# A change to a kernel

A Trainium2 kernel in Tile for eight cores. Each change is traced through the code before it is run; then its result is given, and at the end why.

## The inputs

From the reference program:

~~~python
D_MODEL = 1024
BATCH = 1
SEQ = 256
DEPTH = 1
CHUNK = 64
Q_BLOCK = 128
EPS = 1e-6
N_HEADS = 16
N_KV_HEADS = 4
HEAD_DIM = 64
ROPE_DIM = HEAD_DIM // 4
ROPE_THETA = 500000.0
IDX_HEADS = 8
IDX_DIM = 64
TOPK_MAX = 256
SSD_D_INNER = 2 * D_MODEL
SSD_HEAD_DIM = 64
SSD_HEADS = SSD_D_INNER // SSD_HEAD_DIM
SSD_GROUPS = 4
SSD_STATE = 128
SSD_CONV = 4
SSD_XBC = SSD_D_INNER + 2 * SSD_GROUPS * SSD_STATE
N_EXPERT_GROUPS = 4
EXPERTS_PER_GROUP = 8
EXPERT_TOPK = 2
EXPERT_HIDDEN = 256
Q_W = N_HEADS * HEAD_DIM
KV_W = N_KV_HEADS * HEAD_DIM
IQ_W = IDX_HEADS * IDX_DIM
SPLITS = (Q_W, KV_W, KV_W, IQ_W, IDX_DIM, IDX_HEADS, SSD_D_INNER, SSD_XBC, SSD_HEADS, D_MODEL, D_MODEL)
IN_PROJ_W = sum(SPLITS)
kernel_name = "hybrid_dsa_ssd_hiermoe_block"
~~~

The reference program's inputs, by name, type and shape, before any split over the cores:

~~~text
x: bfloat16 [1, 256, 1024]
attn_norm: bfloat16 [1, 1024]
w_in: bfloat16 [1, 1024, 9320]
q_norm: bfloat16 [1, 64]
k_norm: bfloat16 [1, 64]
idx_k_norm: bfloat16 [1, 64]
conv_w: bfloat16 [1, 4, 3072]
conv_b: bfloat16 [1, 3072]
dt_bias: bfloat16 [1, 32]
a_log: bfloat16 [1, 32]
d_skip: bfloat16 [1, 32]
ssd_norm: bfloat16 [1, 2048]
w_attn_branch: bfloat16 [1, 1024, 1024]
w_ssd_branch: bfloat16 [1, 2048, 1024]
w_out: bfloat16 [1, 1024, 1024]
ffn_norm: bfloat16 [1, 1024]
w_route_group: bfloat16 [1, 1024, 4]
b_route_group: bfloat16 [1, 4]
w_route_expert: bfloat16 [1, 1024, 32]
b_route_expert: bfloat16 [1, 32]
w_gate: bfloat16 [1, 4, 8, 1024, 256]
w_up: bfloat16 [1, 4, 8, 1024, 256]
w_down: bfloat16 [1, 4, 8, 256, 1024]
~~~

## The kernel

This version passes the check below. Parts that the changes do not touch are left out, as marked.

~~~python
import numpy as np
import concourse.bass as bass
from concourse import mybir
from concourse.kernels.custom_comms import mesh
F32 = mybir.dt.float32
BF = mybir.dt.bfloat16
ACT = mybir.ActivationFunctionType
ALU = mybir.AluOpType
AX = mybir.AxisListType
G = [list(range(8))]
C8 = ("core_a", "core_b", "hbm")
NEG = -1.0e30
EPS = 1e-6
CAP = 80
def input_shard_spec():
    return {
        "w_attn_branch": (None, C8, None),
        "w_ssd_branch": (None, C8, None),
        "w_gate": (None, ("core_a", "core_b"), "hbm", None, None),
        "w_up": (None, ("core_a", "core_b"), "hbm", None, None),
        "w_down": (None, ("core_a", "core_b"), "hbm", None, None),
    }
def _tables():
# ... lines 24 to 50 left out
    slt = np.zeros((128, 64))
# ... lines 52 to 63 left out
    cs4 = np.stack([np.tile(cos_[:, own], (1, 1, 4)) for cos_ in (cos2, sin2)], 2)
# ... lines 65 to 71 left out
    return tab, adm8, cs4.reshape(128, 4096).astype(np.float32), tabb, pair.astype(np.float32), np.tile(np.arange(1, 257), (128, 1))
def kernel(tc, ins, outs):
    nc = tc.nc
    V, S, P, T, Q = nc.vector, nc.scalar, nc.gpsimd, nc.tensor, nc.sync
# ... lines 76 to 90 left out
    with tc.sbuf_pool(name="sb", bufs=1) as sb, tc.sbuf_pool(name="sp_", bufs=12) as sp_, tc.sbuf_pool(name="lp_", bufs=4) as lp_, tc.psum_pool(name="pp", bufs=8) as pp:
        def st(name, shape, dt=F32, tag=None):
            return sb.tile(shape, dt, name=name, tag=tag or name)
        def tm(name, shape, dt=F32):
            n = int(np.prod(shape[1:])) * (4 if dt == F32 else 2)
            assert n <= 2048
            return (lp_ if n > 1024 else sp_).tile(shape, dt, name=name, tag="x")
        def ps(name, dt=F32):
            return pp.tile([128, 512 if dt == F32 else 1024], dt, name=name, tag="b")
        S.preload_act_table_set("natural_log_exp_and_others")
        xt = st("xt", [128, 2, 1024], BF, tag="xt")
# ... lines 102 to 106 left out
        S.dma_start(out=gAb[:], in_=ins["attn_norm"][0].rearrange("(k p) -> p k", p=128))
        S.dma_start(out=tabb[:, 0:128], in_=tabb_d[:, 0:128])
        wi = ins["w_in"][0].rearrange("(k p) n -> p k n", p=128)
        def wload(name, off, n, tag=None):
            w = st(name, [128, 8, n], BF, tag=tag)
            Q.dma_start(out=w[:], in_=wi[:, :, bass.ds(off, n)])
            return w
        gB1 = st("gB1", [128, 3, 64], BF)
        S.dma_start(out=gB1[:, 0, :], in_=ins["idx_k_norm"][:, :].to_broadcast([128, 64]))
        wA = st("wA", [128, 8, 848], BF, tag="wA")
        w_i = wA
        Q.dma_start(out=wA[:, :, 512:584], in_=wi[:, :, 2048:2120])
        Q.dma_start(out=wA[:, :, 584:588], in_=wi[:, :, bass.ds(pid * 4 + 7240, 4)])
        Q.dma_start(out=wA[:, :, 0:512], in_=wi[:, :, 1536:2048])
        tab = st("tab", [128, tab_np.shape[1]])
        Q.dma_start(out=tab[:], in_=tab_d[:, :])
        w_B = wload("w_B", grp * 128 + 6216, 128)
        w_C = wload("w_C", grp * 128 + 6728, 128)
        Q.dma_start(out=wA[:, :, 588:716], in_=wi[:, :, bass.ds(pid * 128, 128)])
        Q.dma_start(out=wA[:, :, 716:780], in_=wi[:, :, bass.ds(grp * 64 + 1024, 64)])
        Q.dma_start(out=wA[:, :, 780:844], in_=wi[:, :, bass.ds(grp * 64 + 1280, 64)])
# ... lines 128 to 145 left out
        Q.dma_start(out=vec[0:8, :], in_=ins["ffn_norm"][0].rearrange("(k p) -> k p", p=128))
        Q.dma_start(out=gB1[:, 1, :], in_=ins["q_norm"][:, :].to_broadcast([128, 64]))
        Q.dma_start(out=gB1[:, 2, :], in_=ins["k_norm"][:, :].to_broadcast([128, 64]))
        w_x = wload("w_x", pid * 256 + 4168, 256)
        Q.dma_start(out=tabb[:, 128:960], in_=tabb_d[:, 128:960])
        w_z = wload("w_z", pid * 256 + 2120, 256)
        w_g = st("w_g", [128, 8, 2, 128], BF)
        Q.dma_start(out=w_g[:, :, 0, :], in_=wi[:, :, bass.ds(pid * 128 + 7272, 128)])
        Q.dma_start(out=w_g[:, :, 1, :], in_=wi[:, :, bass.ds(pid * 128 + 8296, 128)])
        wa = st("wa", [128, 1024], BF)
        Q.dma_start(out=wa[:], in_=ins["w_attn_branch"][0])
        ws = st("ws", [128, 2, 1024], BF)
        Q.dma_start(out=ws[:], in_=ins["w_ssd_branch"][0].rearrange("(i p) n -> p i n", p=128))
        pair = st("pair", [128, 128])
        Q.dma_start(out=pair[:], in_=pair_d[:, :])
        iob = st("iob", [128, 256], BF)
        Q.dma_start(out=iob[:], in_=iota_d[:, :])
# ... lines 163 to 175 left out
        def loads0():
            V.memset(wgu[:, :, :, 0, 0:1], 0.0)
            V.memset(wdA[:, 0:2, 0, 0:1], 0.0)
            Q.dma_start(out=rb[:, 0:4], in_=ins["b_route_group"][:, :].to_broadcast([32, 4]))
            Q.dma_start(out=rb[:, 4:36], in_=ins["b_route_expert"][:, :].to_broadcast([32, 32]))
            Q.dma_start(out=wrb[:, :, 0:4], in_=ins["w_route_group"][0].rearrange("(k p) n -> p k n", p=128))
            Q.dma_start(out=wrb[:, :, 4:36], in_=ins["w_route_expert"][0].rearrange("(k p) n -> p k n", p=128))
            for e in range(4):
                for w, nm in ((wg[e], "w_gate"), (wu[e], "w_up")):
                    Q.dma_start(out=w, in_=ins[nm][0, 0, e].rearrange("(k p) n -> p k n", p=128))
            load_d(0)
            load_d(1)
        def load_d(e):
            Q.dma_start(out=wd[e], in_=ins["w_down"][0, 0, e].rearrange("(k p) n -> p k n", p=128))
        def loads1():
            P.memset(wdA[:, 2:4, 0, 0:1], 0.0)
            load_d(2)
            load_d(3)
        def last_trigger():
            return next(i for i in reversed(nc.cur_bb.bb.instructions) if "RemoteDMABroadcast" in type(i).__name__)
        o = 0
        def tb(n):
            nonlocal o
            a = tab[:, o:o + n]; o += n
            return a
        ident, perm, c16, s16, u0, sel, mske, msko = [tb(n) for n in (128, 128, 32, 32, 256, 32, 8, 8)]
        tri = u0[:, 0:128]
        identb, neg2 = tabb[:, 0:128], tabb[:, 128:384]
        sel3 = tabb[0:96, 384:896]
        slt = tabb[:, 896:960]
# ... lines 206 to 213 left out
        def rpow(o_, i_, shape_ap):
            P.tensor_tensor(o_, i_, shape_ap, ALU.pow)
        ET = mybir.EngineType
        def projT(name, lhs):
            p_ = ps(name)
            for k in range(8):
                for hl in range(2):
                    T.matmul(p_[:, 0:256], lhsT=lhs(k), rhs=xhl[:, k, hl, :], start=(k == 0 and hl == 0), stop=(k == 7 and hl == 1))
            return p_
        def projN(p_, t, n, w):
            for k in range(8):
                for hl in range(2):
                    T.matmul(p_[:, 0:n], lhsT=xhl[:, k, hl, t * 128:(t + 1) * 128], rhs=w(k), start=(k == 0 and hl == 0), stop=(k == 7 and hl == 1))
        gA = st("gA", [128, 8])
        xhl = st("xhl", [128, 8, 2, 256], BF)
        xohl = st("xohl", [128, 8, 2, 32], BF)
        ss = st("ss", [128, 2])
        junk = st("junk", [128, 1024], BF)
        es = st("es", [128, 2])
        ms = st("ms", [128, 2])
        rstd = st("rstd", [128, 2])
        RS = st("RS", [128, 256])
        cc = c16.rearrange("p (t d) -> p t d", t=2)
        sn = s16.rearrange("p (t d) -> p t d", t=2)
        with tc.manual_schedule(engines={ET.PE, ET.Activation, ET.DVE}):
            V.tensor_copy(gA[:], gAb[:])
            for k2 in range(4):
                tp = ps("tp", BF)
                for kk in range(2):
                    for t in range(2):
                        k = 2 * k2 + kk
                        T.transpose(tp[:, kk * 256 + t * 128:kk * 256 + (t + 1) * 128], xt[:, t, k * 128:(k + 1) * 128], identb)
                for kk in range(2):
                    k = 2 * k2 + kk
                    S.activation(xhl[:, k, 0, :], tp[:, kk * 256:(kk + 1) * 256], ACT.Copy, scale=gA[:, k:k + 1])
                for kk in range(2):
                    k = 2 * k2 + kk
# ... lines 251 to 258 left out
            for t in range(2):
                S.activation(junk[:], xt[:, t, :], ACT.Square, accum_out=ss[:, t:t + 1])
                S.activation(A1[:, t, :], pi[t][:, 0:76], ACT.Copy)
            V.tensor_scalar(ms[:], ss[:], 1.0 / 1024, EPS, op0=ALU.mult, op1=ALU.add)
            V.tensor_scalar(es[:], ms[:], EPS, None, op0=ALU.mult)
            S.activation(rstd[:], ms[:], ACT.Ln)
            S.activation(rstd[:], rstd[:], ACT.Exp, scale=-0.5)
            iqp = ps("iqp")
            for j in range(4):
                for k in range(8):
                    for hl in range(2):
                        T.matmul(iqp[:, j * 32:(j + 1) * 32], lhsT=w_i[:, k, j * 128:(j + 1) * 128], rhs=xohl[:, k, hl, :], start=(k == 0 and hl == 0), stop=(k == 7 and hl == 1))
            iqs = st("iqs", [128, 128])
            iwp = ps("iwp")
# ... lines 273 to 278 left out
            V.reduce_sum(hs1[:], sq1_[:], axis=AX.X)
            V.scalar_tensor_tensor(hs1[:], hs1[:], 1.0 / 64, es[:], op0=ALU.mult, op1=ALU.add)
            S.activation(hs1[:], hs1[:], ACT.Ln)
            S.activation(hs1[:], hs1[:], ACT.Exp, scale=-0.5)
            S.activation(iqs[:], iqp[:, 0:128], ACT.Copy)
            gBi = st("gBi", [128, 64])
            V.tensor_copy(gBi[:], gB1[:, 0, :])
# ... lines 286 to 290 left out
            for j in range(2):
                V.tensor_tensor(r2_[:, :, j * 8:j * 8 + 8], A1[:, :, 8 - j * 8:16 - j * 8], sn[:, :, j * 8:j * 8 + 8], ALU.mult)
            V.tensor_tensor(A1[:, :, 0:16], r1_[:], r2_[:], ALU.add)
            iqpp = ps("iqpp")
            T.matmul(iqpp[:, 0:128], lhsT=perm, rhs=iqs[:], start=True, stop=True)
# ... lines 296 to 304 left out
            iqT = st("iqT", [128, 128])
            V.tensor_tensor(iqT[:], iqt1[:], iqt2[:], ALU.add)
            S.activation(RS[:], rsp[:, 0:256], ACT.Copy)
            pB = projT("xp", lambda k: w_B[:, k, :])
            ikT = st("ikT", [128, 256])
            tq = ps("tq")
            for t in range(2):
                for b in range(2):
                    T.matmul(tq[b * 64:(b + 1) * 64, t * 128:(t + 1) * 128], lhsT=A1[:, t, 0:64], rhs=ident, start=True, stop=True)
            S.activation(ikT[:], tq[:, 0:256], ACT.Copy)
            vp2 = ps("vp2", BF)
            for i in range(4):
                T.transpose(vp2[:, 16 * i:16 * i + 5], rw[:, i * 128:(i + 1) * 128], identb[0:5, 0:5])
            vvc = st("vvc", [128, 4, 5])
            iws = st("iws", [128, 2])
            iwj = st("iwj", [128, 8])
            wdg = st("wdg", [128, 2, 32])
            for a, mk in enumerate((mske, msko)):
                V.scalar_tensor_tensor(iwj[:], iwp[:, 0:8], 1.0, mk, op0=ALU.mult, op1=ALU.mult, accum_out=iws[:, a:a + 1])
            for a in range(2):
                V.tensor_scalar(wdg[:, a, :], sel, iws[:, a:a + 1], None, op0=ALU.mult)
            rel = st("rel", [128, 2, 256], tag="rel")
            for a in range(2):
                sp = ps("sp")
                T.matmul(sp[:, 0:256], lhsT=iqT[a * 64:(a + 1) * 64, :], rhs=ikT[a * 64:(a + 1) * 64, :], start=True, stop=True)
                S.activation(rel[:, a, :], sp[:, 0:256], ACT.Relu)
            V.tensor_copy(vvc[:], vp2[:, 0:64].rearrange("p (i j) -> p i j", i=4)[:, :, 0:5])
            xc = st("xc", [128, 4, 260], tag="xc")
            P.memset(xc[:, :, 0:3], 0.0)
            sc = st("sc", [128, 4, 256], tag="xt")
            acc = {}
            def cv0(i, p_):
                if p_ is None:
                    V.tensor_tensor(xc[:, i, 3:259], xc[:, i, 3:259], RS[:], ALU.mult)
                else:
                    V.tensor_tensor(xc[:, i, 3:259], p_[:, 0:256], RS[:], ALU.mult)
                acc[i] = tm(f"acc{i}", [128, 256])
                S.activation(acc[i][:], xc[:, i, 0:256], ACT.Identity, scale=vvc[:, i, 0:1], bias=vvc[:, i, 4:5])
            def cvj(i, j):
                V.scalar_tensor_tensor(acc[i][:], xc[:, i, j:j + 256], vvc[:, i, j:j + 1], acc[i][:], op0=ALU.mult, op1=ALU.add)
            def cvt(i):
                th = tm(f"th{i}", [128, 256])
                S.activation(th[:], acc[i][:], ACT.Tanh, scale=0.5)
                return th
            def cvs(i, th):
                V.scalar_tensor_tensor(sc[:, i, :], th[:], 1.0, acc[i][:], op0=ALU.add, op1=ALU.mult)
            dtv = st("dtv", [128, 2, 4])
            dtA = st("dtA", [128, 2, 4])
# ... lines 353 to 357 left out
            for t in range(2):
                V.scalar_tensor_tensor(dtb[:, t, :], A1[:, t, 72:76], rstd[:, t:t + 1], hvf[:, 0, :], op0=ALU.mult, op1=ALU.add)
            dab = st("dab", [128, 2, 4])
            V.tensor_scalar(dab[:], dtb[:], -1.0, None, op0=ALU.mult)
# ... lines 362 to 368 left out
            def cproj(ks):
                for k in ks:
                    for hl in range(2):
                        T.matmul(pC[:, 0:256], lhsT=w_C[:, k, :], rhs=xhl[:, k, hl, :], start=(k == 0 and hl == 0), stop=(k == 7 and hl == 1))
            cproj(range(4))
            scp = ps("scp")
            for a in range(2):
                T.matmul(scp[0:32, 0:256], lhsT=wdg[:, a, :], rhs=rel[:, a, :], start=a == 0, stop=a == 1)
            cproj(range(4, 8))
            cvj(2, 1)
# ... lines 379 to 381 left out
            wk = st("wk", [32, 256])
            V.tensor_tensor(wk[:], scp[0:32, 0:256], adm[:], ALU.add)
            m8 = st("m8", [32, 8])
            nac = st("nac", [128, 2, 4])
            def rnd(n=1):
                for _ in range(n):
                    V.max(m8[:], wk[:])
                    V.match_replace(wk[:], m8[:], wk[:], -3.0e38)
            V.max(m8[:], wk[:])
            cvs(2, th2)
            V.match_replace(wk[:], m8[:], wk[:], -3.0e38)
            V.scalar_tensor_tensor(dtv[:], dtb[:], 0.0, dab[:], op0=ALU.max, op1=ALU.add)
            V.scalar_tensor_tensor(dtA[:], dtv[:], -1.0, Aab[:].unsqueeze(1).to_broadcast([128, 2, 4]), op0=ALU.mult, op1=ALU.mult)
            V.tensor_scalar(dth[:], dtv[:], 0.5, None, op0=ALU.mult)
# ... lines 396 to 402 left out
            T.matmul(acp[:, 0:4], lhsT=tri, rhs=dtA[:, 0, :], start=True, stop=True)
            T.matmul(acp[:, 4:8], lhsT=ones[:], rhs=dtA[:, 0, :], start=True, stop=False)
            T.matmul(acp[:, 4:8], lhsT=tri, rhs=dtA[:, 1, :], start=False, stop=True)
            att = ps("att")
            T.matmul(att[0:4, 0:256], lhsT=dtA[:, 0, :], rhs=u0, start=True, stop=False)
            T.matmul(att[0:4, 128:256], lhsT=dtA[:, 1, :], rhs=tri, start=False, stop=True)
            a3 = st("a3", [96, 256], BF)
            P.memset(a3[:], 0.0)
            ar = st("ar", [4, 256])
            px = [projT("xp", lambda k: w_x[:, k, i * 128:(i + 1) * 128]) for i in range(2)]
            V.max(m8[:], wk[:])
            cv0(3, pC)
            V.match_replace(wk[:], m8[:], wk[:], -3.0e38)
            A = st("A", [128, 2, 3, 64], tag="A")
            VP = st("VP", [128, 2, 2, 128])
            P.memset(VP[:], 0.0)
            for t in range(2):
                S.activation(A[:, t].rearrange("p h d -> p (h d)"), pq[t][:, 0:192], ACT.Copy)
            sq = tm("sq", [128, 2, 3, 64])
            P.tensor_tensor(sq[:], A[:], A[:], ALU.mult)
            for t in range(2):
                for hh in range(2):
                    S.activation(VP[:, t, hh, hh * 64:hh * 64 + 64], pq[t][:, 192:256], ACT.Copy, scale=rstd[:, t:t + 1])
            S.activation(ar[:], att[0:4, 0:256], ACT.Copy)
            V.max(m8[:], wk[:])
            cvj(3, 1)
# ... lines 429 to 431 left out
            V.max(m8[:], wk[:])
            V.scalar_tensor_tensor(hr[:], hr[:], 1.0 / 64, es[:].unsqueeze(2).to_broadcast([128, 2, 3]), op0=ALU.mult, op1=ALU.add)
            V.match_replace(wk[:], m8[:], wk[:], -3.0e38)
            cvj(3, 2)
# ... lines 436 to 439 left out
            for i in range(2):
                S.activation(xc[:, i, 3:259], px[i][:, 0:256], ACT.Copy)
            V.max(m8[:], wk[:])
            cvs(3, th3)
# ... lines 444 to 446 left out
            MB = st("MB", [128, 2, 256], BF)
            mesh.tile_mesh_allgather_device(tc, MB[:], mb[:], "R (t p) k -> S (R p) t k", sizes={"t": 2}, replica_groups=G, stream="a")
            loads0()
            gB = st("gB", [128, 3, 64])
# ... lines 451 to 467 left out
        for j in range(2):
            P.tensor_tensor(q2_[:, :, :, j * 8:j * 8 + 8], A[:, :, :, 8 - j * 8:16 - j * 8], sn[:, :, j * 8:j * 8 + 8].unsqueeze(2).to_broadcast([128, 2, 3, 8]), ALU.mult)
        P.tensor_tensor(A[:, :, :, 0:16], q1_[:], q2_[:], ALU.add)
        P.tensor_copy(a3[0:4, :], ar[:])
        P.tensor_tensor(ar[:], ar[:], a3[0:4, :], ALU.subtract)
# ... lines 473 to 477 left out
        with tc.manual_schedule(engines={ET.PE}):
            vp3 = ps("vp3", BF)
            T.transpose(vp3[:, 0:10], vec[:], identb[0:10, 0:10])
            vv = st("vv", [128, 10])
            V.tensor_copy(vv[:], vp3[:, 0:10])
# ... lines 483 to 485 left out
            for k in range(8):
                T.transpose(op_[:, k * 32:(k + 1) * 32], xo[:, k * 128:(k + 1) * 128], identb[0:32, 0:32])
            S.activation(xoT[:].rearrange("p k q -> p (k q)"), op_[:, 0:256], ACT.Copy)
            zs = st("zs", [128, 2, 256], tag="junk")
            for i in range(2):
                zp = projT("zp", lambda k: w_z[:, k, i * 128:(i + 1) * 128])
                zz = tm(f"zz{i}", [128, 256])
                V.tensor_tensor(zz[:], zp[:, 0:256], RS[:], ALU.mult)
                zt = tm(f"zt{i}", [128, 256])
                S.activation(zt[:], zz[:], ACT.Tanh, scale=0.5)
                V.scalar_tensor_tensor(zs[:, i, :], zt[:], 1.0, zz[:], op0=ALU.add, op1=ALU.mult)
            hT = st("hT", [64, 3, 256])
            tq2 = ps("tq2")
# ... lines 499 to 504 left out
            V.tensor_copy(hT[:, 0:2, :].rearrange("p h n -> p (h n)"), tq2[0:64, :])
            S.activation(hT[:, 2, :], tk2[0:64, 0:256], ACT.Copy)
            yap = ps("yap")
            nm_ = st("nm_", [128, 2, 2]); sm_ = st("sm_", [128, 2, 2]); rc_ = st("rc_", [128, 2, 2])
            lps, pes = [], []
            for t in range(2):
                n = 128 * (t + 1)
                lp = ps("lp")
                T.matmul(lp[:, 0:2 * n], lhsT=identb, rhs=MB[:, t, 0:n].unsqueeze(1).to_broadcast([128, 2, n]), start=True, stop=False)
                for h in range(2):
                    T.matmul(lp[:, h * n:(h + 1) * n], lhsT=hT[:, h, t * 128:(t + 1) * 128], rhs=hT[:, 2, 0:n], start=False, stop=h == 1)
                lps.append(lp)
            for t in range(2):
# ... lines 518 to 532 left out
            T.matmul(gp2[:, 0:128], lhsT=sc[:, 2, 128:256], rhs=sc[:, 3, 128:256], start=True, stop=True)
            S.activation(Gs[:, 0:256], gp[:, 0:256], ACT.Copy, scale=0.25)
            S.activation(Gs[:, 256:384], gp2[:, 0:128], ACT.Copy, scale=0.25)
            Xd = st("Xd", [128, 2, 256], tag="xo")
            for t in range(2):
# ... lines 538 to 545 left out
            for h in range(4):
                bp = ps("bp")
                T.matmul(bp[:, 0:256], lhsT=sel3[:, h * 128:(h + 1) * 128], rhs=a3[:], start=True, stop=False)
                T.matmul(bp[:, 256:384], lhsT=sel3[:, h * 128:(h + 1) * 128], rhs=a3[:, 128:256], start=False, stop=False)
                T.matmul(bp[:, 0:128], lhsT=identb, rhs=neg2[:, 0:128], start=False, stop=False)
                T.matmul(bp[:, 256:384], lhsT=identb, rhs=neg2[:, 0:128], start=False, stop=True)
                S.activation(dec4[:, h, 0:256], bp[:, 0:256], ACT.Exp, bias=nac[:, 0, h:h + 1])
                S.activation(dec4[:, h, 256:384], bp[:, 256:384], ACT.Exp, bias=nac[:, 1, h:h + 1])
            gsx = st("gsx", [128, 2, 8, 32])
            GT = st("GT", [128, 2, 8, 32])
            def gate(a):
                gz = tm(f"gz{a}", [128, 256])
                V.tensor_tensor(gz[:], gpp[:, 0:256], RS[:], ALU.mult)
                S.activation(gsx[:, a].rearrange("p s (t q) -> p t s q", t=2), gz[:].rearrange("p (t s q) -> p t s q", t=2, s=8), ACT.Tanh, scale=0.5)
                mesh.tile_mesh_alltoall_device(tc, GT[:, a], gsx[:, a], "R p S f -> S p R f", replica_groups=G, stream=f"g{a}")
            gpp = ps("gpp")
            pTs = []
            for h in range(2):
                for k in range(4 * h, 4 * h + 4):
                    for hl in range(2):
                        T.matmul(gpp[:, 0:256], lhsT=w_g[:, k, 0, :], rhs=xhl[:, k, hl, :], start=(k == 0 and hl == 0), stop=(k == 7 and hl == 1))
                pt = ps("pt")
                T.transpose(pt[:, 0:128], pes[0][:, h, :], ident)
# ... lines 569 to 571 left out
                if h:
                    S.activation(pT[:], pt[:, 0:384], ACT.Copy)
                else:
                    V.tensor_copy(pT[:], pt[:, 0:384])
                pTs.append(pT)
            yS = st("yS", [128, 2, 2, 256], BF)
            ysq = st("ysq", [128, 2, 256], tag="rel")
            def ypart(i):
                yp = ps("yp")
                for h2 in range(2):
                    h = 2 * i + h2
                    dec = dec4[:, h, :]
                    (P if h >= 2 else V).tensor_tensor(dec, dec, Gs[:], ALU.mult)
                    oo = yp[h2 * 64:(h2 + 1) * 64, :]
                    T.matmul(oo[:, 0:256], lhsT=Xd[:, 0, h * 64:(h + 1) * 64], rhs=dec[:, 0:256], start=True, stop=False)
                    T.matmul(oo[:, 128:256], lhsT=Xd[:, 1, h * 64:(h + 1) * 64], rhs=dec[:, 256:384], start=False, stop=True)
                ya_ = tm(f"ya{i}", [128, 256])
                V.scalar_tensor_tensor(ya_[:], sc[:, i, :], Dc[:, i:i + 1], yp[:, 0:256], op0=ALU.mult, op1=ALU.add)
                V.tensor_tensor(ya_[:], ya_[:], zs[:, i, :], ALU.mult)
                S.activation(yS[:, i, 0, :], ya_[:], ACT.Copy, scale=gS[:, i:i + 1])
                P.tensor_tensor(ysq[:, i, :], ya_[:], ya_[:], ALU.mult)
                V.scalar_tensor_tensor(yS[:, i, 1, :], ya_[:], gS[:, i:i + 1], yS[:, i, 0, :], op0=ALU.mult, op1=ALU.subtract)
            ypart(0)
            for h in range(2):
                pT = pTs[h]
                T.matmul(yap[:, 0:256], lhsT=VP[:, 0, h, :], rhs=pT[:, 0:256], start=h == 0, stop=False)
                T.matmul(yap[:, 128:256], lhsT=VP[:, 1, h, :], rhs=pT[:, 256:384], start=False, stop=h == 1)
            yA = st("yA", [128, 2, 256], BF)
            S.activation(yA[:, 0, :], yap[:, 0:256], ACT.Copy)
            V.tensor_tensor(yA[:, 1, :], yap[:, 0:256], yA[:, 0, :], ALU.subtract)
        PR = st("PR", [128, 2, 2, 2, 2, 512], BF, tag="big")
        pw = [[st("pw00", [128, 2, 2, 512], BF, tag="xc"), st("pw01", [128, 2, 2, 512], BF, tag="w_x")],
              [st("pw10", [128, 2, 2, 512], BF, tag="w_z"), st("pw11", [128, 2, 2, 512], BF, tag="xt")]]
        sso = st("sso", [128, 2])
        SSo = st("SSo", [128, 2])
        rk = st("rk", [128, 2])
        sS = st("sS", [128, 2, 2, 16], BF)
        wrf = st("wrf", [128, 8, 36])
        sel16 = slt[:, 0:16]
        m1 = st("m1", [128, 8, 32])
        MG = st("MG", [128, 8, 2, 32], BF)
# ... lines 613 to 615 left out
        HT = st("HT", [128, 2, 8, 128], BF, tag="xo4")
        sq1 = tm("sq1", [128, 8, 32])
        hg = tm("hg", [128, 8, 32])
        def partial(b, hf, lhs, w, n, mid=None):
            for t in range(2):
                pp_ = ps("pp_")
                for j in range(n):
                    for hl in range(2):
                        T.matmul(pp_[:], lhsT=lhs(j, hl)[:, t * 128:(t + 1) * 128], rhs=w(j)[:, hf * 512:(hf + 1) * 512], start=(j == 0 and hl == 0), stop=(j == n - 1 and hl == 1))
                d_ = pw[b][hf][:, t]
                S.activation(d_[:, 0, :], pp_[:], ACT.Copy)
                V.tensor_tensor(d_[:, 1, :], pp_[:], d_[:, 0, :], ALU.subtract)
                if t == 0 and mid is not None:
                    mid()
            mesh.tile_mesh_alltoall_device(tc, PR[:, b, hf].rearrange("p t a n -> p (t a n)"), pw[b][hf][:].rearrange("p t a n -> p (t a n)"), "R (S q) f -> S (R q) f", replica_groups=G, stream=f"p{b}{hf}")
        def core_sum(b, hf):
            mp_ = ps("mp_")
            for d in range(4):
                for t in range(2):
                    terms = [(0, sS[:, t, 0, :]), (1, sS[:, t, 0, :]), (0, sS[:, t, 1, :])] if b else [(0, sel16), (1, sel16)]
                    for n, (hl, r_) in enumerate(terms):
                        T.matmul(mp_[:, d * 32 + t * 16:d * 32 + t * 16 + 16], lhsT=PR[:, b, hf, t, hl, d * 128:(d + 1) * 128], rhs=r_, start=n == 0, stop=n == len(terms) - 1)
            dd = slice(hf * 4, hf * 4 + 4)
            mv = mp_[:, 0:128].rearrange("p (d q) -> p d q", d=4)
            V.scalar_tensor_tensor((mm if b else m1)[:, dd, :], GT[:, b, dd, :], 1.0, mv, op0=ALU.add, op1=ALU.mult)
            if b:
                V.tensor_tensor(mm[:, dd, :], mm[:, dd, :], m1[:, dd, :], ALU.add)
                S.activation(MG[:, dd, 0, :], mm[:, dd, :], ACT.Copy)
                V.tensor_tensor(MG[:, dd, 1, :], mm[:, dd, :], MG[:, dd, 0, :], ALU.subtract)
        def warm(n):
            wp = ps("wp")
            for k in range(n):
                T.matmul(wp[:, 0:256], lhsT=xhl[:, 0, 0, 0:128], rhs=xhl[:, 0, 0, :], start=k == 0, stop=k == n - 1)
        rman = tc.manual_schedule(engines={ET.PE, ET.Activation, ET.DVE})
        rman.__enter__()
        if True:
# ... lines 652 to 660 left out
            V.tensor_copy(sso[:], sspp[:, 0:2])
            mesh.tile_mesh_alltoall_device(tc, SSo[:], sso[:], "R (S q) f -> S (R q) f", replica_groups=G, stream="q")
            partial(1, 0, *fs_)
            gate(0)
            rkp = ps("rkp")
            def rkm():
                T.matmul(rkp[:, 0:2], lhsT=pair[:], rhs=SSo[:], start=True, stop=True)
                V.tensor_scalar(rk[:], rkp[:, 0:2], 1.0 / 512, 4 * EPS, op0=ALU.mult, op1=ALU.add)
                rpow(rk[:], rk[:], mhalf[:, 0:2])
            partial(1, 1, *fs_)
# ... lines 671 to 673 left out
            for t in range(2):
                V.scalar_tensor_tensor(sS[:, t, 1, :], sel16, rk[:, t:t + 1], sS[:, t, 0, :], op0=ALU.mult, op1=ALU.subtract)
            gpp = projT("gpp", lambda k: w_g[:, k, 1, :])
            gate(1)
            with tc.issue_after(last_trigger()):
                loads1()
            S.activation(wrf[:], wrb[:], ACT.Copy)
            trib = st("trib", [128, 128], BF)
            S.activation(trib[:], tri, ACT.Copy)
            core_sum(0, 0)
            core_sum(0, 1)
# ... lines 685 to 689 left out
            for rh in range(2):
                for dh in range(2):
                    for d in range(4):
                        for R in range(4 * rh, 4 * rh + 4):
                            T.matmul(xps[dh][:, d * 64:(d + 1) * 64], lhsT=wo[:, R, (4 * dh + d) * 128:(4 * dh + d + 1) * 128], rhs=MG[:, R].rearrange("p a q -> p (a q)"), start=(R == 0 and d == 0), stop=(R == 7 and d == 3))
            for dh in range(2):
                dd = slice(4 * dh, 4 * dh + 4)
                xv = xps[dh][:, 0:256].rearrange("p (d a q) -> p d a q", d=4, a=2)
                V.scalar_tensor_tensor(x1[:, dd, :], xv[:, :, 0, :], 0.5, xoT[:, dd, :], op0=ALU.mult, op1=ALU.add)
                V.scalar_tensor_tensor(x1[:, dd, :], xv[:, :, 1, :], 0.5, x1[:, dd, :], op0=ALU.mult, op1=ALU.add)
                V.tensor_tensor(h16[:, dd, :], x1[:, dd, :], gF[:, dd].unsqueeze(2).to_broadcast([128, 4, 32]), ALU.mult)
                mesh.tile_mesh_allgather_device(tc, HT[:, dh], h16[:, dd, :].rearrange("p d q -> p (d q)"), "R p f -> S p R f", replica_groups=G, stream=f"h{dh}")
                S.activation(sq1[:, dd, :], x1[:, dd, :], ACT.Square)
            V.tensor_tensor(hg[:], x1[:], gF.unsqueeze(2).to_broadcast([128, 8, 32]), ALU.mult)
# ... lines 704 to 707 left out
            r1 = st("r1", [32, 1])
            V.tensor_scalar(r1[:], np_[0:32, 0:1], 1.0 / 1024, EPS, op0=ALU.mult, op1=ALU.add)
            rpow(r1[:], r1[:], mhalf[0:32, 0:1])
            rp = ps("rp")
# ... lines 712 to 714 left out
            for d in range(8):
                T.transpose(htp[0:32, d * 128:(d + 1) * 128], h16[:, d, :], identb)
            htk = st("htk", [32, 1024], BF)
            S.activation(htk[:], htp[0:32, :], ACT.Copy)
            rd = st("rd", [32, 32])
            V.tensor_scalar(rd[:], ident[0:32, 0:32], r1[:], None, op0=ALU.mult)
            ap0 = ps("ap_")
            for k in range(4):
                T.matmul(ap0[:, 0:256], lhsT=wg[0][:, k, 0:128], rhs=HT[:, 0, :, k * 32:(k + 1) * 32], start=k == 0, stop=False)
            rpb = ps("rpb")
            T.matmul(rpb[:, 0:32], lhsT=ones[0:32, :], rhs=rd[:], start=True, stop=True)
            r1f = st("r1f", [128, 32])
            S.activation(r1f[:], rpb[:, 0:32], ACT.Copy)
        R1 = st("R1", [128, 8, 32], tag="RS")
        mesh.tile_mesh_allgather_device(tc, R1[:], r1f[:], "R p f -> S p R f", replica_groups=G, stream="r")
        lg = st("lg", [32, 36])
        V.scalar_tensor_tensor(lg[:], rp[0:32, 0:36], r1[:], rb[:], op0=ALU.mult, op1=ALU.add)
        gm = st("gm", [32, 4])
        V.reduce_max(gm[:, 0:1], lg[:, 0:4], axis=AX.X)
# ... lines 734 to 738 left out
        el = st("el", [32, 32])
        V.tensor_tensor(el[:].rearrange("p (g e) -> p g e", g=4), lg[:, 4:36].rearrange("p (g e) -> p g e", g=4), goh[:].unsqueeze(2).to_broadcast([32, 4, 8]), ALU.add)
        t8 = st("t8", [32, 8])
        V.max(t8[:], el[:])
# ... lines 743 to 745 left out
        SEL = st("SEL", [128, 2, 33], BF)
        with tc.issue_after(last_trigger()):
          mesh.tile_mesh_allgather_device(tc, SEL[:], sm[:], "R (t p) k -> S (R p) t k", sizes={"t": 2}, replica_groups=G, stream="m")
        HTK = st("HTK", [128, 2, 1024], BF, tag="w_g")
        with tc.issue_after(last_trigger()):
            mesh.tile_mesh_allgather_device(tc, HTK[:], htk[:], "R (t p) k -> S (R p) t k", sizes={"t": 2}, replica_groups=G, stream="t")
        nv = st("nv", [32, 4])
        V.tensor_scalar(nv[:, 0:1], t8[:, 0:1], -1.0, None, op0=ALU.mult)
        S.activation(nv[:, 1:2], t8[:, 1:2], ACT.Exp, bias=nv[:, 0:1])
        V.tensor_scalar(nv[:, 1:2], nv[:, 1:2], 1.0, gm[:, 2:3], op0=ALU.add, op1=ALU.mult)
        V.reciprocal(nv[:, 2:3], nv[:, 1:2])
        V.tensor_scalar(nv[:, 2:3], nv[:, 2:3], 0.5, None, op0=ALU.mult)
# ... lines 758 to 764 left out
        CW = st("CW", [128, 2, 33])
        mesh.tile_mesh_allgather_device(tc, CW[:], cwt[:], "R (t p) k -> S (R p) t k", sizes={"t": 2}, replica_groups=G, stream="w")
        mkf = st("mkf", [128, 2])
        mkr = st("mkr", [128, 2])
# ... lines 769 to 776 left out
        def gate_up(e, f, first=None):
            pr = []
            for w in (wg[e], wu[e]):
                ap_ = first or ps("ap_")
                ks = range(4, 8) if first else range(8)
                first = None
                for k in ks:
                    T.matmul(ap_[:, 0:256], lhsT=w[:, k, f * 128:(f + 1) * 128], rhs=HT[:, k // 4, :, (k % 4) * 32:(k % 4 + 1) * 32], start=k == 0, stop=k == 7)
                pr.append(ap_)
            return pr
        def tok(ap):
            return ap.rearrange("p (r t q) -> p r t q", r=8, t=2)
        def act_a(pr, e, f):
            gg = tm(f"eg{e}{f}", [128, 256])
            V.tensor_tensor(gg[:], pr[0][:, 0:256], R1f, ALU.mult)
            th = tm(f"eth{e}{f}", [128, 256])
            S.activation(th[:], gg[:], ACT.Tanh, scale=0.5)
            return gg, th
        def act_b(gg, th, pr, a, f):
            V.scalar_tensor_tensor(th[:], th[:], 1.0, gg[:], op0=ALU.add, op1=ALU.mult)
            V.tensor_tensor(a[:, f, :].rearrange("p (t r q) -> p r t q", t=2, r=8), tok(th[:]), tok(pr[1][:, 0:256]), ALU.mult)
        def down(e, a, t, hf):
            dn_ = ps("dn")
            for f in range(2):
                T.matmul(dn_[:], lhsT=a[:, f, t * 128:(t + 1) * 128], rhs=wd[e][:, f, hf * 512:(hf + 1) * 512], start=f == 0, stop=f == 1)
            return dn_
        def weights(sfx):
            cwo = st(f"cwo{sfx}", [128, 2, 4])
            V.tensor_copy(cwo[:], CW[:, :, bass.ds(pidv * 4, 4)])
            cwr = st(f"cwr{sfx}", [128, 2, 4])
            V.tensor_tensor(cwr[:], cwo[:], CW[:, :, 32:33].to_broadcast([128, 2, 4]), ALU.mult)
            return cwo, cwr
        pr0 = gate_up(0, 0, ap0)
        a00 = act_a(pr0, 0, 0)
        V.reduce_max(mkb[:, 2:4], SEL[:, :, bass.ds(pidv * 4 + 1, 3)], axis=AX.X)
        pr1 = [ps("ap_") for _ in range(2)]
        def half(i, ks):
            for k in ks:
                T.matmul(pr1[i][:, 0:256], lhsT=(wg, wu)[i][0][:, k, 128:256], rhs=HT[:, k // 4, :, (k % 4) * 32:(k % 4 + 1) * 32], start=k == 0, stop=k == 7)
        half(0, range(8))
        pc = ps("pc")
        T.matmul(pc[:, 0:3], lhsT=trib[:], rhs=mkb[:, 2:5], start=True, stop=False)
        T.matmul(pc[:, 0:3], lhsT=onesb[:], rhs=mkb[:, 1:4], start=False, stop=False)
        T.matmul(pc[:, 0:3], lhsT=onesb[:], rhs=mkb[:, 0:3], start=False, stop=True)
        V.tensor_tensor(mkr[:], mkb[:, 2:4], SEL[:, :, 32], ALU.mult)
        a01 = act_a(pr1, 0, 1)
        half(1, range(8))
        V.tensor_copy(cnt[:], pc[0:1, 2:3])
        V.tensor_copy(pos[:], pc[:, 0:3])
        for t in range(2):
            V.tensor_scalar(p1r[:, t, :], iob[:, 0:CAP], pos[:, t:t + 1], mkr[:, t:t + 1], op0=ALU.is_equal, op1=ALU.mult)
        act_b(*a00, pr0, a0, 0)
        act_b(*a01, pr1, a0, 1)
        V.tensor_copy(mkf[:], mkb[:, 2:4])
        rman.__exit__(None, None, None)
        w0 = st("w0", [128, 2, 1], BF)
        cwb = st("cwb", [128, 2, 3], BF)
        nc.gpsimd.tensor_tensor(w0[:], CW[:, :, bass.ds(pidp * 4, 1)], CW[:, :, 32:33], ALU.mult)
        nc.gpsimd.tensor_copy(cwb[:], CW[:, :, bass.ds(pidp * 4 + 1, 3)])
        xl = st("xl", [128, 2, 8, 32], BF, tag="ws")
        nc.gpsimd.tensor_copy(xl[:, 0], x1[:])
        nc.gpsimd.tensor_tensor(xl[:, 1], x1[:], xl[:, 0], ALU.subtract)
        ENG = (ET.PE, ET.Activation, ET.DVE)
        cv = nc.values_load(cnt[0:1, 0:1], engines=ENG, min_val=0, max_val=256)
        po = [st("po0", [128, 2, 512], BF, tag="xc"), st("po1", [128, 2, 512], BF, tag="w_x")]
        PO = [st("PO0", [128, 2, 512], BF, tag="w_z"), st("PO1", [128, 2, 512], BF, tag="xt")]
        with tc.If(cv > CAP) as cmp_:
            _, cwr = weights("o")
            yacc = st("yacc", [128, 2, 1024], tag="xhl")
            for e in range(4):
                if e:
                    a = st("aov", [128, 2, 256], BF)
                    for f in range(2):
                        pr = gate_up(e, f)
                        act_b(*act_a(pr, e, f), pr, a, f)
                else:
                    a = a0
                for t in range(2):
                    for hf in range(2):
                        hs = slice(hf * 512, (hf + 1) * 512)
                        dn_ = down(e, a, t, hf)
                        if e == 0:
                            V.tensor_scalar(yacc[:, t, hs], dn_[:], cwr[:, t, e:e + 1], None, op0=ALU.mult)
                        else:
                            V.scalar_tensor_tensor((po[hf][:, t, :] if e == 3 else yacc[:, t, hs]), dn_[:], cwr[:, t, e:e + 1], yacc[:, t, hs], op0=ALU.mult, op1=ALU.add)
        with cmp_.Else():
            with tc.manual_schedule(engines={ET.PE, ET.Activation, ET.DVE}):
                hs_ = st("hs_", [128, 8, CAP], BF, tag="wa")
                for kh in range(2):
                    g_ = ps("g_")
                    for k in range(4):
                        for t in range(2):
                            T.matmul(g_[:, k * CAP:(k + 1) * CAP], lhsT=HTK[:, t, (4 * kh + k) * 128:(4 * kh + k + 1) * 128], rhs=p1r[:, t, :], start=t == 0, stop=t == 1)
                    o_ = hs_[:, 4 * kh:4 * kh + 4, :].rearrange("p k n -> p (k n)")
                    S.activation(o_, g_[:, 0:4 * CAP], ACT.Copy)
                cb = ps("cb")
                for t in range(2):
                    T.matmul(cb[:, t * 128:(t + 1) * 128], lhsT=w0[:, t, :].to_broadcast([128, 128]), rhs=identb, start=t == 0, stop=t == 1)
                a0s = st("a0s", [128, 2, 256], BF)
                V.tensor_tensor(a0s[:], a0[:], cb[:, 0:256].unsqueeze(1).to_broadcast([128, 2, 256]), ALU.mult)
                for t in range(2):
                    V.tensor_scalar(p01[:, t, :], iob[:, 0:CAP], pos[:, t:t + 1], mkf[:, t:t + 1], op0=ALU.is_equal, op1=ALU.mult)
                dc, ub = [], [None, None, None, cb]
                cws = st("cws", [128, 3, CAP], tag="w_C")
                acts = {}
                for e in range(1, 5):
                    if e < 4:
                        u_ = ub[e] = ub[e] or (ub[1] if e == 2 else ps("u_"))
                        for f in range(2):
                            for gi, w in enumerate((wg[e], wu[e])):
                                c0 = (2 * f + gi) * CAP
                                for k in range(8):
                                    T.matmul(u_[:, c0:c0 + CAP], lhsT=w[:, k, f * 128:(f + 1) * 128], rhs=hs_[:, k, :], start=k == 0, stop=k == 7)
                        uv = u_[:, 0:4 * CAP].rearrange("p (f g n) -> p f g n", f=2, g=2)
                        th = tm(f"ct{e}", [128, 2, CAP])
                        S.activation(th[:], uv[:, :, 0, :], ACT.Tanh, scale=0.5)
                        V.scalar_tensor_tensor(th[:], th[:], 1.0, uv[:, :, 0, :], op0=ALU.add, op1=ALU.mult)
                        V.tensor_tensor(th[:], th[:], uv[:, :, 1, :], ALU.mult)
                        if e == 1:
                            scs = {}
                            def dense0(t, hf):
                                scs[t, hf] = ps("sc_")
                                for f in range(2):
                                    T.matmul(scs[t, hf][:], lhsT=a0s[:, f, t * 128:(t + 1) * 128], rhs=wd[0][:, f, hf * 512:(hf + 1) * 512], start=f == 0, stop=False)
                            dense0(0, 0)
                            dense0(1, 0)
                            for j in range(3):
                                for t in range(2):
                                    T.matmul(cb[:, j * CAP:(j + 1) * CAP], lhsT=cwb[:, t, j:j + 1].to_broadcast([128, 128]), rhs=p01[:, t, :], start=t == 0, stop=t == 1)
                            for t in range(2):
                                T.matmul(cb[0:CAP, 256 + t * 128:384 + t * 128], lhsT=p01[:, t, :], rhs=identb, start=True, stop=True)
                            S.activation(cws[:].rearrange("p e n -> p (e n)"), cb[:, 0:3 * CAP], ACT.Copy)
                            S.activation(ptT[0:CAP].rearrange("p t n -> p (t n)"), cb[0:CAP, 256:512], ACT.Copy)
                            for i in range(2):
                                dc.append(ps("dc"))
                        a = st(f"ac{e}", [128, 2, CAP], BF)
                        V.tensor_tensor(a[:], th[:], cws[:, e - 1, :].unsqueeze(1).to_broadcast([128, 2, CAP]), ALU.mult)
                        acts[e] = a
                    if e == 4:
                        dense0(0, 1)
                    if e > 1:
                        for hf in range(2):
                            for f in range(2):
                                T.matmul(dc[hf][0:CAP, :], lhsT=acts[e - 1][:, f, :], rhs=wd[e - 1][:, f, hf * 512:(hf + 1) * 512], start=e == 2 and f == 0, stop=e == 4 and f == 1)
                dense0(1, 1)
                S.activation(dcb[0:CAP, 0, :], dc[0][0:CAP, :], ACT.Copy)
                V.tensor_copy(dcb[0:CAP, 1, :], dc[1][0:CAP, :])
                for hf in range(2):
                    for t in range(2):
                        T.matmul(scs[t, hf][:], lhsT=ptT[0:CAP, t, :], rhs=dcb[0:CAP, hf, :], start=False, stop=True)
                    S.activation(po[hf][:, 0, :], scs[0, hf][:], ACT.Copy)
                    V.tensor_copy(po[hf][:, 1, :], scs[1, hf][:])
        with tc.manual_schedule(engines={ET.PE, ET.Activation, ET.DVE}):
            for hf in range(2):
                mesh.tile_mesh_alltoall_device(tc, PO[hf][:].rearrange("p t n -> p (t n)"), po[hf][:].rearrange("p t n -> p (t n)"), "R (S q) f -> S (R q) f", replica_groups=G, stream=f"o{hf}")
            fo = st("fo", [32, 1024], BF)
            fps = []
            for hf in range(2):
                fp = ps("fp")
                for d in range(4):
                    for h in range(2):
                        T.matmul(fp[0:32, d * 128:(d + 1) * 128], lhsT=xl[:, h, hf * 4 + d, :], rhs=identb, start=d == 0 and h == 0, stop=False)
                fps.append(fp)
            FO = st("FO", [32, 2, 8, 512], BF, tag="big")
            ov = out.rearrange("(t r q) n -> t q r n", t=2, r=8)
            for hf in range(2):
                fp = fps[hf]
                for t in range(2):
                    T.matmul(fp[0:32, :], lhsT=slt[:, t * 32:(t + 1) * 32], rhs=PO[hf][:, t, :], start=False, stop=t == 1)
                hs = slice(hf * 512, (hf + 1) * 512)
                if hf:
                    S.activation(fo[:, hs], fp[0:32, :], ACT.Copy)
                else:
                    V.tensor_copy(fo[:, hs], fp[0:32, :])
                mesh.tile_mesh_allgather_device(tc, FO[:, hf], fo[:, hs], "R p f -> S p R f", replica_groups=G, stream=f"f{hf}")
                for t in range(2):
                    Q.dma_start(out=ov[t][:, :, hs], in_=FO[t * 16:(t + 1) * 16, hf])
~~~

## The check

Each version is built for the chip and then run in the instruction-level simulator with its race detector on. The run must end, and the outputs must be finite and agree with the reference within bounds. A version can fail by a data race, a semaphore race, a deadlock, NaN or inf, wrong values, a read of memory that it has not written, or a refusal by the build. The simulator fills memory that was never written with NaN and refuses most reads of bytes that still belong to an earlier tile. Tile gives a tile its slot at its first write; tiles of one tag take their slots in the order in which the code first writes them, while other ready work may be reordered; a deadlock over slots is found when the kernel is built.

## Change 1, to the kernel above

~~~diff
--- before.py
+++ after.py
@@ -838,8 +838,8 @@
         nc.gpsimd.tensor_tensor(xl[:, 1], x1[:], xl[:, 0], ALU.subtract)
         ENG = (ET.PE, ET.Activation, ET.DVE)
         cv = nc.values_load(cnt[0:1, 0:1], engines=ENG, min_val=0, max_val=256)
-        po = [st("po0", [128, 2, 512], BF, tag="xc"), st("po1", [128, 2, 512], BF, tag="w_x")]
-        PO = [st("PO0", [128, 2, 512], BF, tag="w_z"), st("PO1", [128, 2, 512], BF, tag="xt")]
+        po = [st(f"po{i}", [128, 2, 256], BF, tag=t) for i, t in enumerate(("junk", "w_x", "xc", "w_g"))]
+        PO = [st(f"PO{i}", [128, 2, 256], BF, tag=t) for i, t in enumerate(("w_z", "xt", "rel", "RS"))]
         with tc.If(cv > CAP) as cmp_:
             _, cwr = weights("o")
             yacc = st("yacc", [128, 2, 1024], tag="xhl")
@@ -858,7 +858,9 @@
                         if e == 0:
                             V.tensor_scalar(yacc[:, t, hs], dn_[:], cwr[:, t, e:e + 1], None, op0=ALU.mult)
                         else:
-                            V.scalar_tensor_tensor((po[hf][:, t, :] if e == 3 else yacc[:, t, hs]), dn_[:], cwr[:, t, e:e + 1], yacc[:, t, hs], op0=ALU.mult, op1=ALU.add)
+                            for i in range(2):
+                                ci, cs = slice(i * 256, (i + 1) * 256), slice(hf * 512 + i * 256, hf * 512 + (i + 1) * 256)
+                                V.scalar_tensor_tensor((po[2 * hf + i][:, t, :] if e == 3 else yacc[:, t, cs]), dn_[:, ci], cwr[:, t, e:e + 1], yacc[:, t, cs], op0=ALU.mult, op1=ALU.add)
         with cmp_.Else():
             with tc.manual_schedule(engines={ET.PE, ET.Activation, ET.DVE}):
                 hs_ = st("hs_", [128, 8, CAP], BF, tag="wa")
@@ -924,30 +926,32 @@
                 for hf in range(2):
                     for t in range(2):
                         T.matmul(scs[t, hf][:], lhsT=ptT[0:CAP, t, :], rhs=dcb[0:CAP, hf, :], start=False, stop=True)
-                    S.activation(po[hf][:, 0, :], scs[0, hf][:], ACT.Copy)
-                    V.tensor_copy(po[hf][:, 1, :], scs[1, hf][:])
+                    for i in range(2):
+                        cs = slice(i * 256, (i + 1) * 256)
+                        S.activation(po[2 * hf + i][:, 0, :], scs[0, hf][:, cs], ACT.Copy)
+                        V.tensor_copy(po[2 * hf + i][:, 1, :], scs[1, hf][:, cs])
         with tc.manual_schedule(engines={ET.PE, ET.Activation, ET.DVE}):
-            for hf in range(2):
-                mesh.tile_mesh_alltoall_device(tc, PO[hf][:].rearrange("p t n -> p (t n)"), po[hf][:].rearrange("p t n -> p (t n)"), "R (S q) f -> S (R q) f", replica_groups=G, stream=f"o{hf}")
+            for i in range(4):
+                mesh.tile_mesh_alltoall_device(tc, PO[i][:].rearrange("p t n -> p (t n)"), po[i][:].rearrange("p t n -> p (t n)"), "R (S q) f -> S (R q) f", replica_groups=G, stream=f"o{i}")
             fo = st("fo", [32, 1024], BF)
             fps = []
-            for hf in range(2):
+            for i in range(4):
                 fp = ps("fp")
-                for d in range(4):
+                for d in range(2):
                     for h in range(2):
-                        T.matmul(fp[0:32, d * 128:(d + 1) * 128], lhsT=xl[:, h, hf * 4 + d, :], rhs=identb, start=d == 0 and h == 0, stop=False)
+                        T.matmul(fp[0:32, d * 128:(d + 1) * 128], lhsT=xl[:, h, i * 2 + d, :], rhs=identb, start=d == 0 and h == 0, stop=False)
                 fps.append(fp)
-            FO = st("FO", [32, 2, 8, 512], BF, tag="big")
+            FO = st("FO", [32, 4, 8, 256], BF, tag="big")
             ov = out.rearrange("(t r q) n -> t q r n", t=2, r=8)
-            for hf in range(2):
-                fp = fps[hf]
+            for i in range(4):
                 for t in range(2):
-                    T.matmul(fp[0:32, :], lhsT=slt[:, t * 32:(t + 1) * 32], rhs=PO[hf][:, t, :], start=False, stop=t == 1)
-                hs = slice(hf * 512, (hf + 1) * 512)
-                if hf:
-                    S.activation(fo[:, hs], fp[0:32, :], ACT.Copy)
+                    T.matmul(fps[i][0:32, 0:256], lhsT=slt[:, t * 32:(t + 1) * 32], rhs=PO[i][:, t, :], start=False, stop=t == 1)
+                cs = slice(i * 256, (i + 1) * 256)
+                if i % 2:
+                    V.tensor_copy(fo[:, cs], fps[i][0:32, 0:256])
                 else:
-                    V.tensor_copy(fo[:, hs], fp[0:32, :])
-                mesh.tile_mesh_allgather_device(tc, FO[:, hf], fo[:, hs], "R p f -> S p R f", replica_groups=G, stream=f"f{hf}")
-                for t in range(2):
-                    Q.dma_start(out=ov[t][:, :, hs], in_=FO[t * 16:(t + 1) * 16, hf])
+                    S.activation(fo[:, cs], fps[i][0:32, 0:256], ACT.Copy)
+                mesh.tile_mesh_allgather_device(tc, FO[:, i], fo[:, cs], "R p f -> S p R f", replica_groups=G, stream=f"f{i}")
+            for i in range(4):
+                for t, q in enumerate((Q, S)):
+                    q.dma_start(out=ov[t][:, :, i * 256:(i + 1) * 256], in_=FO[t * 16:(t + 1) * 16, i])
~~~

### Trace

1. The diff, in order.
 - Hunk 1: `po` goes from two [128,2,512] BF tiles (tags xc, w_x) to four [128,2,256] BF tiles (tags junk, w_x, xc, w_g). `PO` goes from two tiles (w_z, xt) to four (w_z, xt, rel, RS).
 - Hunk 2, `tc.If` branch: the `scalar_tensor_tensor` for e = 1..3 is split over two 256-column pieces, and at e = 3 it writes `po[2 * hf + i]`.
 - Hunk 3, Else branch: each evacuation of `scs[t, hf]` is split in two.
 - Hunk 3, tail: four all-to-alls on streams o0..o3, four `fp` banks, `FO` as [32,4,8,256], four allgathers on f0..f3, and output DMAs on Q and S after all gathers.

2. Sizes. A `po` or `PO` tile takes 2*256*2 = 1024 bytes per partition.
 - junk holds 2048 (`junk` 1024*2, `zs` 2*256*4). w_x, w_g and w_z hold 4096 each. xc holds 4*260*4 = 4160. xt holds 4096. rel holds 2048. RS holds 256*4 = 1024.
 - All eight tiles fit, and no tag grows.
 - `FO` is 4*8*256*2 = 16384 bytes, the same as before and the same as `PR`. Space closes.

3. If-branch columns.
 - For hf = 0, i = 0: `ci` is 0:256, `cs` is 0:256, target `po[0]`. For hf = 1, i = 1: `ci` is 256:512, `cs` is 768:1024, target `po[3]`.
 - `yacc[:, t, hs]` is written whole at e = 0, so every piece has its earlier sum.
 - The one PSUM input is `dn_`, which is legal on VectorE. The columns close.

4. Else-branch columns.
 - hf = 0 gives `po[0]` and `po[1]` from columns 0:256 and 256:512 of `scs[t,0]`. hf = 1 gives `po[2]` and `po[3]`.
 - ScalarE reads `scs[0,hf]` and VectorE reads `scs[1,hf]`, which are separate `ps` tiles and so separate banks. No bank is shared.

5. Tail arithmetic.
 - For i = 0, `xl` blocks 0 and 1 go to fp columns 0:128 and 128:256. For i = 1 the blocks are 2 and 3, and for i = 3 they are 6 and 7. All 8 blocks are covered once.
 - The start flag is set only at d = 0, h = 0. The Trainium skill's PSUM page says that clears the written bits of the whole bank on the touched quadrant. So d = 1, h = 0 overwrites and h = 1 adds.
 - The two `slt` matmuls add over 0:256, with the last one stopping. Columns 256:512 of fp are never read.
 - Four fp tiles fit in eight banks, since the branch's banks are finished before them in trace order. Values close.

6. Gathers and outputs.
 - `FO[:, i]` is 8*256 per row. `ov[t][:, :, i*256:(i+1)*256]` is [16,8,256], and the source `FO[t*16:(t+1)*16, i]` is [16,8,256].
 - The eight output DMAs write disjoint DRAM. S issues plain DMAs, which that queue may do. Each is a read of `FO` after its gather, a dependency that Tile records.

7. Tags of `PO`. Who still reads the earlier tenants?
 - w_z and xt held `pw10` and `pw11`, as before.
 - rel held `ysq`, filled in `ypart`; its readers appear to lie in left-out lines before the router.
 - RS holds `R1`, presumably the tensor behind `R1f`, whose defining line is left out. `act_a` reads `R1f` before the conditional and in the If branch for e = 1..3.
 - `PO[3]` is first written after the whole conditional, so every such reader precedes it in program order. No circular need arises from these four.

8. Tags of `po`, which are first written inside the conditional. Which earlier tenants are still accessed at or after those writes?
 - junk: the last visible tenant is `zs`, read in `ypart`, long before.
 - w_x: `pw01`, the source of an all-to-all before the router.
 - xc: `pw00`, likewise.
 - w_g: `HTK = st("HTK", [128, 2, 1024], BF, tag="w_g")`, filled by the stream "t" gather. Its reader is `lhsT=HTK[:, t, (4 * kh + k) * 128:(4 * kh + k + 1) * 128]`, and that line stands in the Else branch.

9. Pool `sb` has `bufs=1`, so w_g is one slot. Its tenants are `w_g`, then `HTK`, then `po3`. At run time only one branch executes, so is the order harmless?
 - On the Else path alone the order of reads and writes would be. The 16 `g_` matmuls read `HTK` first, and `po[3]` is written at hf = 1, i = 1 at the end.
 - The If branch is traced first, though. At e = 3, t = 0, hf = 1, i = 1 its `V.scalar_tensor_tensor` is the first write of `po[3]` in code order, and there it asks for the w_g slot.

10. Can the slot be free at that point?
 - The release of `HTK` depends on all accessors of `HTK`, and those include the `g_` matmuls of the Else branch.
 - The Else must directly follow its If, and each block is scheduled as a discrete unit that nothing outside can enter. So the `g_` matmuls cannot be moved ahead of the write in the If block.
 - The write of `po[3]` needs the release of `HTK`; the release needs the Else matmuls; the Else matmuls come only after the If block is complete, which includes the write. That is a cycle over one slot.

11. Does the printed code close this elsewhere?
 - The earlier tags for `po`, xc and w_x, have no tenant accessed in the Else branch.
 - The other tile that the If branch places over an old tag is `yacc` on xhl, and `xhl` has no reader in the printed Else.
 - `hs_` on wa and `cws` on w_C are first written in the Else.
 - `po3` on w_g is thus the only tile first written in the If branch whose predecessor is still to be read in the Else. No printed line touches or frees `HTK` before the conditional in a way that ends its life.

12. Weighing. Columns, banks, sizes and the output order close. The fault is the w_g slot: it is requested in the If branch while `HTK` stays live until the Else branch. It does not depend on timing or on the runtime value of `cv`, because slots are assigned when the kernel is built, before any simulation. The forecast is a slot deadlock found at the build. What remains open is whether the builder treats the two branches as alternatives when it releases a tile.

Verdict before the run: it deadlocks (chance of passing: 13 in 100).

### Result

The version deadlocked.

~~~text
concourse.bass_interp.DeadlockException: Deadlock detected!
Tile po3_1440 (needed by I-1663, InstTensorScalarPtr from kernel.py::863) is waiting for a slot of tag 'w_g' of pool 'sb' (bufs=1); all of that tag's slots are held by HTK_1325.
If the tiles on a line above must be live at the same time, raise bufs= for their tag or give some of them another tag.
Core 0, ins I-2231, BassTileRelease from test.py::544 deadlocked waiting for instruction I-1663, InstTensorScalarPtr from kernel.py::863 to complete in instruction I-2231
Core 0, ins I-2231, BassTileRelease from test.py::544 deadlocked waiting for instruction I-1673, InstTensorScalarPtr from kernel.py::863 to complete in instruction I-2231
Core 0 deadlocked waiting for tile slot po3_1440 (space=SB, bytes=524288, tag=Some("w_g_sb_103")) in instruction I-1663
Core 0 deadlocked waiting for tile slot po3_1440 (space=SB, bytes=524288, tag=Some("w_g_sb_103")) in instruction I-1673
~~~

## Trying a fix

Steps 9 and 10 found this: I-1663 at kernel.py::863 is the If arm's `V.scalar_tensor_tensor`, first to write `po3_1440`, while `HTK_1325` holds `w_g`'s one slot. The tile needs another home; `sp_` has twelve 1024-byte slots, enough without growing.

~~~diff
--- before.py
+++ after.py
@@ -839,5 +839,5 @@
         ENG = (ET.PE, ET.Activation, ET.DVE)
         cv = nc.values_load(cnt[0:1, 0:1], engines=ENG, min_val=0, max_val=256)
-        po = [st(f"po{i}", [128, 2, 256], BF, tag=t) for i, t in enumerate(("junk", "w_x", "xc", "w_g"))]
+        po = [st(f"po{i}", [128, 2, 256], BF, tag=t) for i, t in enumerate(("junk", "w_x", "xc"))] + [tm("po3", [128, 2, 256], BF)]
         PO = [st(f"PO{i}", [128, 2, 256], BF, tag=t) for i, t in enumerate(("w_z", "xt", "rel", "RS"))]
         with tc.If(cv > CAP) as cmp_:
~~~

`tm` counts 512 * 2 = 1024 bytes, so `po3` goes to `sp_` and no pool grows. Its earlier tenants there are short-lived `eg` and `eth` tiles, and the Else arm adds only three `ct` tiles, so twelve slots suffice. Left open are `junk`, which a left-out tile might claim, the doubled number of collective streams, and a fault in the tail that the build stop hid. A pass is likelier than not. Chance of passing: 74 in 100.

The patched version was refused by the build.

~~~text
AssertionError: incompatible tile allocation for po3_1440 in control-flow merge
~~~

### A second try, on top of the first

The build no longer names `w_g`, so the first deadlock is gone; the patch fell short. The whole message is that `po3_1440` has an incompatible allocation in the control-flow merge. Both arms write `po[3]`: the If arm in its `V.scalar_tensor_tensor` at e = 3, the Else arm in `S.activation` and `V.tensor_copy`. A tile gets its slot at its first write, and none precedes the conditional. A tag of `sb` has one slot, so both arms agree on `po0` to `po2`. `sp_` has twelve; after different `eg`, `eth` and `ct` tiles the arms likely chose different ones. The all-to-all after the join reads one place. The repair can fix the slot before `tc.If`. One early write does so without trusting an `sb` tag whose tenants may be left out.

~~~diff
--- before.py
+++ after.py
@@ -840,4 +840,5 @@
         cv = nc.values_load(cnt[0:1, 0:1], engines=ENG, min_val=0, max_val=256)
         po = [st(f"po{i}", [128, 2, 256], BF, tag=t) for i, t in enumerate(("junk", "w_x", "xc"))] + [tm("po3", [128, 2, 256], BF)]
+        nc.gpsimd.memset(po[3][:, 0, 0:1], 0.0)
         PO = [st(f"PO{i}", [128, 2, 256], BF, tag=t) for i, t in enumerate(("w_z", "xt", "rel", "RS"))]
         with tc.If(cv > CAP) as cmp_:
~~~

The memset takes the slot before the conditional, and the arms' overwrites of that element must follow it, so both enter with one allocation. `po3` then holds one of twelve slots through the join, leaving eleven for the arms' short-lived tiles. All elements sent are still written by either arm. Remaining risks are a left-out tenant of `junk`, the semaphores of the added streams, and a tail fault never yet reached. A pass is likelier than not. Chance of passing: 75 in 100.

The patched version passed the check.

The run confirms that one write before `tc.If` gives `po3` a slot that both arms accept; the patched version was not run on a chip. The patch cures the fault and keeps the four-way split. It gives up one of the twelve `sp_` slots until the all-to-all has read `po3`, and the arms' writes over the element that the small Pool memset wrote wait for it. The first try named only the latest tenants of `sp_`: the printed `acc`, `th`, `zz`, `zt`, `gz` and `ya` tiles, among others, use it earlier, and the If arm adds twelve `eg` and `eth` tiles. That the arms had chosen different slots was inferred. No other printed place needs mending.

## Why change 1 failed

A tile's slot is freed only by its release, which depends on all its accessors, and a tile written before an If and used inside it or its Else keeps its slot until that conditional ends. This is the language's rule. Before the change `po0` and `po1` sat on xc and w_x, whose earlier tenants `pw00` and `pw01` have no printed access in the Else.

The second fault came from the first patch. A tile written in both arms and used after the join must have one allocation in both; the refusal shows that rule. A one-slot tag meets it by itself, and a tag with several slots meets it here through a first write before the conditional.

On a chip. The build stops while the instructions are being ordered, so no program exists and nothing reaches a chip.

The trace in hindsight. Steps 8 to 10 decided it, and they hold: they listed the earlier tenant of each `po` tag, found the `HTK` reader in the Else and followed the release. Step 7 rested on left-out lines for the readers of `ysq` and for `R1f`. Step 12 left open whether the builder treats the branches as alternatives; the result settles that it does not for this slot. The column split, `fp` banks and output order of steps 3 to 6 also stand in the patched version, whose pass supports them on the paths that the run executed.

To carry over. When a tile first written in an If branch is given the tag of an older tile in a `bufs=1` pool, look for accesses of that older tile in either branch and after the conditional; if the older tile was written before the conditional, one in either branch keeps the slot held and stops the build, while accesses before the conditional alone do not. If the tile moves to a tag with several slots, both branches write it and it is used after the join, the branches must agree on its slot; a first write before the conditional is one way to ensure that.
